# A change to a kernel

A Trainium2 kernel in raw Bass. Each change is traced through the code before it is run; then its result is given, and at the end why.

## The inputs

From the reference program:

~~~python
D_MODEL = 1024
BATCH = 1
SEQ = 512
DEPTH = 2
DEC_BATCH = 1
DEC_SEQ = 32
PAST_LEN = 1024
CHUNK = 64
N_EVEN = (DEPTH + 1) // 2
N_ODD = DEPTH // 2
D_A = D_MODEL // 2
D_B = D_MODEL // 2
CONV_A_WIDTH = 31
POOL_WINDOWS = (2, 4, 8, 16)
N_POOL_GROUPS = len(POOL_WINDOWS)
D_POOL_GROUP = D_B // N_POOL_GROUPS
POOL_BUF = max(POOL_WINDOWS) - 1
D_IN_EVEN = 2 * D_A + D_B
D_C = D_MODEL
CONV_C_WIDTH = 3
PEER_HEADS = 8
PEER_NKEYS = 128
PEER_EXPERTS = PEER_NKEYS * PEER_NKEYS
PEER_TOPK = 16
PEER_DQ = 256
PEER_DHALF = PEER_DQ // 2
PEER_BLOCK = 128
N_MOD = 6
EPS = 1e-6
kernel_name = 'hybrid_conv_pool_peer_stream_step'
~~~

The reference program's inputs, by name, type and shape:

~~~text
x_prompt: float32 [1, 512, 1024]
x_sample: float32 [1, 32, 1024]
state_conv_a: float32 [1, 1, 30, 512]
state_pool_b: float32 [1, 1, 15, 512]
state_conv_c: float32 [1, 1, 2, 1024]
c_prompt: float32 [1, 1024]
c_sample: float32 [1, 1024]
norm_mix_g: float32 [2, 1024]
norm_ffn_g: float32 [2, 1024]
w_ada: float32 [2, 1024, 6144]
b_ada: float32 [2, 6144]
w_in_even: float32 [1, 1024, 1536]
dw_a: float32 [1, 31, 512]
db_a: float32 [1, 512]
ln_a_g: float32 [1, 512]
ln_a_b: float32 [1, 512]
w_pool: float32 [1, 4, 128, 128]
pool_scale: float32 [1, 512]
w_out_even: float32 [1, 1024, 1024]
w_in_odd: float32 [1, 1024, 3072]
dw_c: float32 [1, 3, 1024]
w_out_odd: float32 [1, 1024, 1024]
peer_wq: float32 [2, 1024, 2048]
peer_k1: float32 [2, 8, 128, 128]
peer_k2: float32 [2, 8, 128, 128]
peer_u: float32 [2, 16384, 1024]
peer_v: float32 [2, 16384, 1024]
final_g: float32 [1024]
~~~

## The kernel

This version passes the check below. Parts that the changes do not touch are left out, as marked.

~~~python
from contextlib import ExitStack, contextmanager
import numpy as np
import concourse.bass as bass
from concourse import mybir
ALU = mybir.AluOpType
ACT = mybir.ActivationFunctionType
AX = mybir.AxisListType
F32 = mybir.dt.float32
U32 = mybir.dt.uint32
P = 128
D = 1024
KD = D // P
LAYERS = 2
NP_, NS_ = 512, 32
T = NP_ + NS_
HALF = T // 2
DA = 512
KA = DA // P
WA, WC = 31, 3
WINDOWS = (2, 4, 8, 16)
PB = max(WINDOWS) - 1
HEADS, NKEYS, TOPK = 8, 128, 16
NQ = 2 * HEADS
EPS = 1e-6
NEG = float(np.float32(-3.0e38))
SLOT = 4096
RING = 4
PAIRS = 4
GROUPS = NKEYS // 4
BODIES = GROUPS // 2
SUB = 8
STEP = 32
ADA_SLOTS, IN_SLOTS, OUT_SLOTS, Q_SLOTS = 12, (3, 6), 2, 4
FRONT = tuple(ADA_SLOTS + IN_SLOTS[l] + OUT_SLOTS + Q_SLOTS for l in range(LAYERS))
EA_PAD, EB_PAD, EC_PAD = WA - 1, PB, WC - 1
EA_W, EB_W, EC_W = T + 2 * EA_PAD, T + 2 * EB_PAD, T + 2 * EC_PAD
VECTORS = [("norm_mix_g", LAYERS * KD), ("norm_ffn_g", LAYERS * KD), ("b_ada", LAYERS * 6 * KD), ("db_a", KA),
           ("ln_a_g", KA), ("ln_a_b", KA), ("pool_scale", KA), ("final_g", KD), ("dw_a", KA * WA),
           ("dw_c", KD * WC), ("c", KD * 2)]
VEC_AT = {}
VEC_N = 0
# ... lines 42 to 44 left out
class Count:
    def __init__(self, n=0):
        self.n, self.turns = n, []
    def at(self, ahead=0):
        value = self.n + ahead
        for turn, per in self.turns:
            value = turn * per + value
        return value
    def over(self, by):
        value = self.n // by
        for turn, per in self.turns:
            value = turn * (per // by) + value
        return value
@contextmanager
def loop(eng, times, *steps):
    with eng.Fori(0, times) as turn:
        starts = [c.n for c, _ in steps]
        for c, per in steps:
            c.turns.append((turn, per))
        yield turn
        for (c, per), start in zip(steps, starts):
            c.turns.pop()
            assert c.n - start == per, (c.n - start, per)
            c.n = start + per * times
class Walk:
    def __init__(self):
        self.use, self.act, self.dve = Count(), Count(), Count()
    def take(self, reader, n=1):
        self.use.n += n
        (self.act if reader == "act" else self.dve).n += n
        return self.use.n - 1
    def steps(self, act=0, dve=0):
        return (self.use, act + dve), (self.act, act), (self.dve, dve)
def _schedule():
    use = act = 0
    last, gate_act, expert_use, expert_act = [], [], [], []
    for l in range(LAYERS):
# ... lines 82 to 93 left out
        act += NQ
        gate_act.append(act)
        use += 5 * 8 + (T // STEP) * 8
        act += 5 * 6 + (T // STEP) * 8
        expert_use.append(use)
        expert_act.append(act)
        for g in range(GROUPS):
            last += [use + 12 * g + 4, use + 12 * g + 12]
        use += 12 * GROUPS
        act += 4 * GROUPS
    return last, gate_act, expert_use, expert_act
LAST_USE, GATE_ACT, EXPERT_USE, EXPERT_ACT = _schedule()
TILE_LINKS = 11
def build(nc, xT, vectors, state_a, state_b, state_c, w_pool, keys, front_w, U, V,
          out_y, out_ap, out_as, out_bp, out_bs, out_cp, out_cs, gates_dram):
    with ExitStack() as ctx:
        def sb(name, shape, dt=F32):
            return ctx.enter_context(nc.sbuf_tensor(name, shape, dt))
        def sem(name):
            return ctx.enter_context(nc.semaphore(name))
        X = sb("X", [P, KD, T])
        H = sb("H", [P, KD, T])
        ACCF = sb("ACC", [P, KD * T])
        ACC = ACCF[:, :].rearrange("p (k t) -> p k t", k=KD)
        Z = ACC
        ring = sb("ring", [P, RING, SLOT])
# ... lines 120 to 127 left out
        mod = sb("mod", [P, LAYERS, 6 * KD, 2])
        scale = sb("scale", [P, LAYERS, 2, KD, 2])
        cact = sb("cact", [P, KD, 2])
        stat = sb("stat", [P, 3, T])
        carrier = sb("carrier", [P, 4])
        arena = sb("arena", [P, 18176])
        def part(at, *shape, dt=F32):
            n = int(np.prod(shape))
            assert at + n <= 18176, at + n
            v = arena[:, at:at + n]
            if dt is not F32:
                v = v.bitcast(dt)
            names = "abcd"[:len(shape)]
            if len(shape) > 1:
                sizes = {k: s for k, s in zip(names, shape)}
                v = v.rearrange(f"p ({' '.join(names)}) -> p {' '.join(names)}", **sizes)
            return v
        def vecs(name):
            at, n = VEC_AT[name]
            return vec[:, at:at + n]
        EA = part(0, KA, EA_W)
        EB = part(2416, KA, EB_W)
        CONV = part(4712, KA, EB_W)
        YC = part(7008, KA, T)
        SQ = part(9184, KA, T)
        PL = part(11360, KA, T)
        SG = part(13536, 2, T)
        PT = part(14624, 2, EB_W)
        BG = part(0, KD, T)
        EC = part(4352, KD, EC_W)
        YO = part(8736, KD, EC_W)
        QT = part(0, NQ, T)
        CAND = part(8704, HEADS, TOPK * TOPK)
        GG = part(8704, TOPK, P)
        ZAP = part(10752, HEADS, TOPK * TOPK)
        ZT = part(10752, NQ, NKEYS)
        GT = part(10752, TOPK, P)
        IT = part(12800, 2, P)
        BD = part(13056, SUB, HEADS, TOPK)
        O2 = part(14080, SUB, P)
        O1 = part(15104, 2, SUB, P)
        ROWS = part(17152, SUB, P)
        small = stat[:, :, :].rearrange("p a t -> p (a t)")
        V16 = small[:, 0:256].rearrange("p (h j k) -> p h j k", h=HEADS, j=2)
        I16 = small[:, 256:512].bitcast(U32).rearrange("p (h j k) -> p h j k", h=HEADS, j=2)
        IF = small[:, 512:768].rearrange("p (j h k) -> p j h k", j=2, h=HEADS)
        C8 = small[:, 768:896].rearrange("p (h k) -> p h k", h=HEADS)
        ZS = small[:, 896:904]
        RZ = small[:, 904:912]
        stage = ACCF[:, 0:4096].rearrange("p (s g t e) -> p s g t e", s=2, g=BODIES, t=16)
        GB = arena[:, 0:2 * T * 8]
        WT = part(8704, 2, 4, T)
        AG = part(13056, 2, T)
        PS = ctx.enter_context(nc.psum_tensor("PS", [P, PAIRS, 1024], F32))
        vec_in, x_in, state_in, pool_in, keys_in = (sem(x) for x in "vec_in x_in state_in pool_in keys_in".split())
        slot_in = [sem(f"slot_in{i}") for i in range(RING)]
        mm_done = sem("mm_done")
        act_read = sem("act_read")
        dve_read = sem("dve_read")
        consts_made, pads_made, c_in = sem("consts_made"), sem("pads_made"), sem("c_in")
        c_sigmoid, cact_ready, mod_ready = sem("c_sigmoid"), sem("cact_ready"), sem("mod_ready")
        x_ready, sq_ready, std_ready, xn_ready, h_ready = (sem(x) for x in "x_ready sq_ready std_ready xn_ready h_ready".split())
        glu_ready, pooled, conv_ready, centered, ln_sig, z_ready = (
            sem(x) for x in "glu_ready pooled conv_ready centered ln_sig z_ready".split())
        shifted, exped, gates_ready = sem("shifted"), sem("exped"), sem("gates_ready")
        bd_ready, o1_ready, o2_ready = sem("bd_ready"), sem("o1_ready"), sem("o2_ready")
        g_written = [sem(f"g_written{i}") for i in range(2)]
        g_in, w_ready, acc_zero = sem("g_in"), sem("w_ready"), sem("acc_zero")
        dve_step, pool_step, y_ready, y_out, state_out = (sem(x) for x in "dve_step pool_step y_ready y_out state_out".split())
        SEG = ((0, NP_, 0), (NP_, T, 1))
        mod_at = {"sh1": 0, "sc1": 1, "g1": 2, "sh2": 3, "sc2": 4, "g2": 5}
        CONSTS = 6
        NORM = (0, KD + KA, 2 * KD + KA, 3 * KD + KA, 4 * KD + KA)
        ORDER = ((1, 0), (1, 1), (2, 0), (1, 2), (2, 1), (1, 3), (2, 2), (2, 3))
        M1, M2 = (0, 1, 3, 5), (2, 4, 6, 7)
        STEPS = T // STEP
        def ps(u, n=T):
            return PS[:, u % PAIRS, 0:n]
        def ps_halves(u):
            return PS[:, u % PAIRS, :].rearrange("p (b c) -> p b c", b=2)[:, :, 0:HALF]
        block = ctx.enter_context(nc.Block())
        @block.sync
        def _(sp):
            n = 0
            def load(src, over=None):
                nonlocal n
                if over is None and n >= RING:
                    over = LAST_USE[n - RING]
                if over is not None:
                    sp.wait_ge(mm_done, over)
                sp.dma_start(ring[:, n % RING, :], src).then_inc(slot_in[n % RING], 16)
                n += 1
            sp.dma_start(vec[:, :], vectors).then_inc(vec_in, 16)
            sp.dma_start(X[:, :, :], xT).then_inc(x_in, 16)
            f = 0
            view = gates_dram.rearrange("p g t e -> g p (t e)")
            for s in range(2):
                sp.sem_inc(g_written[s], 16)
            for l in range(LAYERS):
                while f < sum(FRONT[:l + 1]):
                    load(front_w[f])
                    f += 1
                    if f == sum(FRONT[:l]) + ADA_SLOTS:
                        sp.dma_start(keyT[:, :, :], keys[l]).then_inc(keys_in, 16)
                for k in range(2):
                    load(U[l, k])
                    load(V[l, k])
                def spill(tile, step, bodies):
                    for s in range(2):
                        sp.wait_ge(act_read, step * 8 + tile * 38 + (GATE_ACT[l] + 6 + M2[2 * s + 1] + 1))
                        sp.dma_start(gates_dram[:, :, bass.ds(tile * P + step * STEP + 16 * s, 16), :],
                                     stage[:, s, :, :, :]).then_inc(g_written[s], 16)
                with sp.Fori(0, 4) as tile:
# ... lines 241 to 243 left out
                for s in range(2):
                    sp.wait_ge(g_written[s], 16 * ((l + 1) * STEPS + 1))
                sp.wait_ge(mm_done, EXPERT_USE[l])
                sp.wait_ge(act_read, EXPERT_ACT[l])
                for k in range(2):
                    if k:
                        sp.wait_ge(g_in, 16 * (l * BODIES + k))
                    sp.dma_start(GB[:, k * T * 8:(k + 1) * T * 8], view[k]).then_inc(g_in, 16)
                with sp.Fori(0, BODIES - 2) as turn:
                    start = n
                    for k in range(2):
                        load(U[l, bass.ds(turn * 2 + (2 + k), 1)].rearrange("o p n -> (o p) n"),
                             turn * 24 + (EXPERT_USE[l] + 12 * k + 4))
                        load(V[l, bass.ds(turn * 2 + (2 + k), 1)].rearrange("o p n -> (o p) n"),
                             turn * 24 + (EXPERT_USE[l] + 12 * k + 12))
                    n = start + 4 * (BODIES - 2)
                    sp.wait_ge(w_ready, turn * 8 + (l * NKEYS + 10))
                    sp.wait_ge(g_in, turn * 16 + 16 * (l * BODIES + 2))
                    sp.dma_start(GB[:, bass.ds((turn % 2) * (T * 8), T * 8)],
                                 view[bass.ds(turn + 2, 1)].rearrange("o p n -> (o p) n")).then_inc(g_in, 16)
                for k in range(2):
                    load(U[l, GROUPS - 2 + k])
                    load(V[l, GROUPS - 2 + k])
            for k in range(KD):
                sp.wait_ge(y_ready, k + 1)
                sp.dma_start(out_y[:, k, :], H[:, k, :]).then_inc(y_out, 16)
            sp.wait_ge(y_out, 16 * KD)
            sp.wait_ge(state_out, 16 * 6)
        @block.tensor
        def _(pe):
            w, slot, wts, sub = Walk(), Count(), Count(2), Count()
            last = [None] * PAIRS
            def begin(reader):
                pair = w.use.n % PAIRS
                if last[pair] is not None:
                    who, value = last[pair]
                    pe.wait_ge(act_read if who == "act" else dve_read, value)
                u = w.take(reader)
                last[pair] = (reader, (w.act if reader == "act" else w.dve).at())
                return u
            def drained():
                for who, count in ((act_read, w.act), (dve_read, w.dve)):
                    if count.n:
                        pe.wait_ge(who, count.at())
            def from_turn_before(reader):
                count = w.act if reader == "act" else w.dve
                for i in range(PAIRS):
                    last[(w.use.n + i) % PAIRS] = (reader, count.at(i - PAIRS + 1))
            def slot_ready():
                pe.wait_ge(slot_in[slot.n % RING], slot.over(RING) * 16 + 16)
                slot.n += 1
                return ring[:, (slot.n - 1) % RING, :]
            def project(slots, src, readers, ready):
                for s in range(slots):
                    wt = slot_ready()
                    for m in range(4):
                        u = begin(readers[4 * s + m])
                        for k in range(KD):
                            if s == 0 and m == 0:
                                ready(k)
                            for a, b, _ in SEG:
                                mm = pe.matmul(ps(u)[:, a:b], wt[:, k * 512 + m * P:k * 512 + (m + 1) * P], src[:, k, a:b],
                                               start=(k == 0), stop=(k == KD - 1))
                        mm.then_inc(mm_done, 1)
            def column_sums(src, chunks, semaphore, value, gap=0):
                u = begin("dve")
                for k in range(chunks):
                    pe.wait_ge(semaphore, value + k)
                    for a, b, s in SEG:
                        mm = pe.matmul(ps(u)[:, a:b], ones[:, :], src[:, k, a + s * gap:b + s * gap],
                                       start=(k == 0), stop=(k == chunks - 1))
                mm.then_inc(mm_done, 1)
            def ada_slots():
                for _ in range(4):
                    wt = slot_ready()
                    u = begin("dve")
                    for m in range(4):
                        for k in range(KD):
                            mm = pe.matmul(ps(u)[:, 2 * m:2 * m + 2], wt[:, k * 512 + m * P:k * 512 + (m + 1) * P],
                                           cact[:, k, :], start=(k == 0), stop=(k == KD - 1))
                    mm.then_inc(mm_done, 1)
            pe.wait_ge(consts_made, CONSTS)
            pe.wait_ge(cact_ready, 1)
            for l in range(LAYERS):
# ... lines 328 to 355 left out
                for t in range(5):
# ... lines 357 to 369 left out
                    for j in range(2):
                        u = begin("act")
                        pe.transpose(ps(u, P), IF[:, j, :, :].rearrange("p h k -> p (h k)"), ident[:, :]).then_inc(mm_done, 1)
                    drained()
                    with loop(pe, 4 if t < 4 else 1, *w.steps(act=8), (sub, 4)):
# ... lines 375 to 377 left out
                        for which, s in ORDER:
                            u = begin("act")
                            if which == 1:
                                pe.wait_ge(bd_ready, sub.at(s + 1))
                                pe.wait_ge(o2_ready, sub.at(s + 1))
                                for i in range(SUB):
                                    mm = pe.matmul(ps(u, 1024)[:, i * P:(i + 1) * P],
                                                   BD[:, i, :, :].rearrange("p h k -> p (h k)"), O2[:, i, :],
                                                   start=True, stop=True)
                            else:
                                pe.wait_ge(o1_ready, sub.at(s + 1))
                                pe.wait_ge(act_read, r_count[s])
                                for i in range(SUB):
                                    mm = pe.matmul(ps(u, 1024)[:, i * P:(i + 1) * P], ROWS[:, i, :], O1[:, s % 2, i, :],
                                                   start=True, stop=True)
                            mm.then_inc(mm_done, 1)
                        sub.n += 4
                    from_turn_before("act")
                drained()
                with loop(pe, BODIES, *w.steps(act=8, dve=16), (slot, 4), (wts, 8)):
                    from_turn_before("dve")
                    for grp in range(2):
                        wt = slot_ready()
                        for j in range(4):
                            u = begin("act")
                            for k in range(KD):
                                for half in range(2):
                                    mm = pe.matmul(ps_halves(u)[:, half, :], wt[:, k * 512 + j * P:k * 512 + (j + 1) * P],
                                                   H[:, k, half * HALF:(half + 1) * HALF], start=(k == 0), stop=(k == KD - 1))
                            mm.then_inc(mm_done, 1)
                        wt = slot_ready()
                        for c in range(KD):
                            u = begin("dve")
                            for j in range(4):
                                if c == 0:
                                    pe.wait_ge(w_ready, wts.at(j + 1))
                                for half in range(2):
                                    mm = pe.matmul(ps_halves(u)[:, half, :], wt[:, j * D + c * P:j * D + (c + 1) * P],
                                                   WT[:, grp, j, half * HALF:(half + 1) * HALF], start=(j == 0), stop=(j == 3))
                            mm.then_inc(mm_done, 1)
                        wts.n += 4
                from_turn_before("dve")
            column_sums(H, KD, sq_ready, NORM[4] + 1)
        @block.scalar
        def _(act):
            w, sub, body, wts = Walk(), Count(), Count(1), Count(2)
            def next_use():
                act.wait_ge(mm_done, w.use.at(1))
                return w.take("act")
            def squares(src, dst, chunks, semaphore, value):
                for k in range(chunks):
                    act.wait_ge(semaphore, value + k)
                    act.activation(dst[:, k, :], src[:, k, :], ACT.Square).then_inc(sq_ready, 1)
            def root():
                w.take("dve")
                act.wait_ge(dve_read, w.dve.at())
                act.activation(stat[:, 1, :], stat[:, 0, :], ACT.Sqrt).then_inc(std_ready, 1)
            def modulate(l, which):
                sh = mod_at["sh1" if which == 0 else "sh2"] * KD
                for k in range(KD):
                    act.wait_ge(xn_ready, NORM[2 * l + which] + k + 1)
                    for a, b, s in SEG:
                        ins = act.activation(H[:, k, a:b], H[:, k, a:b], ACT.Identity,
                                             scale=scale[:, l, which, k, s:s + 1], bias=mod[:, l, sh + k, s:s + 1])
                    ins.then_inc(h_ready, 1)
            def store_state(dst, src):
                act.dma_start(dst, src).then_inc(state_out, 16)
            act.dma_start(EA[:, :, EA_PAD + NP_:2 * EA_PAD + NP_], state_a).then_inc(state_in, 16)
            act.dma_start(EB[:, :, EB_PAD + NP_:2 * EB_PAD + NP_], state_b).then_inc(state_in, 16)
# ... lines 447 to 449 left out
            for l in range(LAYERS):
# ... lines 451 to 518 left out
                def tile_and_steps(t, steps):
                    before = w.use.at()
                    w.take("dve", 2)
                    act.wait_ge(shifted, t + 1)
                    flat = CAND.rearrange("p h k -> p (h k)")
                    act.activation(flat, flat, ACT.Exp).then_inc(exped, 1)
                    act.wait_ge(mm_done, before)
                    for j in range(4):
                        u = next_use()
                        act.copy(GT[:, 4 * j:4 * j + 4, :].rearrange("p a t -> p (a t)"), ps(u, 512)).then_inc(act_read, 1)
                    for j in range(2):
                        u = next_use()
                        act.copy(IT[:, j, :], ps(u, P)).then_inc(act_read, 1)
                    with loop(act, steps, *w.steps(act=8), (sub, 4), (body, 1)):
                        start = w.use.n
                        for which, s in ORDER:
                            if which == 1:
                                act.wait_ge(mm_done, w.use.at(start - w.use.n + (M2[s - 1] + 1 if s else 0)))
                                u = next_use()
                                act.copy(ROWS.rearrange("p t k -> p (t k)"), ps(u, 1024)).then_inc(act_read, 1)
                            else:
                                if s % 2 == 0:
                                    act.wait_ge(g_written[s // 2], body.at() * 16)
                                u = next_use()
                                dst = stage[:, s // 2, :, SUB * (s % 2):SUB * (s % 2) + SUB, :]
                                act.copy(dst, ps(u, 1024).rearrange("p (t g e) -> p g t e", t=SUB, e=8)).then_inc(act_read, 1)
                        sub.n += 4
                        body.n += 1
                with loop(act, 4, (w.use, 40), (w.act, 38), (w.dve, 2), (sub, 16), (body, 4)) as turn:
                    tile_and_steps(turn + 5 * l, 4)
                tile_and_steps(5 * l + 4, 1)
                act.wait_ge(o1_ready, sub.at())
                act.wait_ge(mm_done, w.use.at())
                with loop(act, BODIES, *w.steps(act=8, dve=16), (wts, 8)):
                    for grp in range(2):
                        for j in range(4):
                            u = next_use()
                            act.wait_ge(w_ready, wts.at(j - 1))
                            act.activation(AG[:, j % 2, :].rearrange("p (b c) -> p b c", b=2), ps_halves(u),
                                           ACT.Gelu_apprx_tanh).then_inc(act_read, 1)
                        wts.n += 4
                        w.take("dve", KD)
            squares(X, H, KD, x_ready, KD + 1)
            root()
        @block.gpsimd
        def _(pool):
            w, sub = Walk(), Count()
            steps = 0
            def link(ins):
                nonlocal steps
                steps += 1
                ins.then_inc(pool_step, 1)
                pool.wait_ge(pool_step, steps)
            pool.memset(ones[:, :], 1.0).then_inc(consts_made, 1)
            link(pool.memset(ident[:, :], 0.0))
# ... lines 574 to 587 left out
            for l in range(LAYERS):
# ... lines 589 to 619 left out
                w.take("act", NQ)
                def tile_and_steps(steps):
                    w.take("dve", 2)
                    w.take("act", 6)
                    transposed = w.act.at()
                    with loop(pool, steps, *w.steps(act=8), (sub, 4)) as turn:
                        pool.wait_ge(act_read, transposed)
                        for s in range(4):
                            tok = bass.ds(turn * STEP + SUB * s, SUB)
                            pool.wait_ge(mm_done, w.use.at(M1[s - 1] + 1 if s else -2))
                            pool.tensor_tensor(BD, GT[:, :, tok].rearrange("p a t -> p t a").unsqueeze(2)
                                               .to_broadcast([P, SUB, HEADS, TOPK]),
                                               head_mask[:, :].unsqueeze(1).unsqueeze(3).to_broadcast([P, SUB, HEADS, TOPK]),
                                               ALU.mult).then_inc(bd_ready, 1)
                        w.take("act", 8)
                        sub.n += 4
# ... lines 636 to 639 left out
                    pool.wait_ge(g_written[s], 16 * ((l + 1) * STEPS + 1))
                pool.memset(ACCF[:, :], 0.0).then_inc(acc_zero, 1)
                w.take("act", 8 * BODIES)
                w.take("dve", 16 * BODIES)
        @block.vector
        def _(dve):
            w, step, sub, wts = Walk(), Count(), Count(), Count()
            carried = [0]
            def next_use():
                dve.wait_ge(mm_done, w.use.at(1))
                return w.take("dve")
            def link(ins):
                ins.then_inc(dve_step, 1)
                step.n += 1
                settle(dve_step, step.at())
            def settle(semaphore, value):
                dve.wait_ge(semaphore, value)
                if not isinstance(value, int):
                    carried[0] += 1
                    dve.memset(carrier[:, carried[0] % 3:carried[0] % 3 + 1], 0.0)
            def inverse_root(n, width):
                u = next_use()
                dve.tensor_scalar(stat[:, 0, :], ps(u), 1.0 / width, EPS, ALU.mult, ALU.add).then_inc(dve_read, 1)
                dve.wait_ge(std_ready, n)
                link(dve.reciprocal(stat[:, 2, :], stat[:, 1, :]))
                link(dve.tensor_tensor(stat[:, 1, :], stat[:, 0, :], stat[:, 2, :], ALU.mult))
                link(dve.tensor_tensor(stat[:, 1, :], stat[:, 1, :], stat[:, 2, :], ALU.mult))
                link(dve.tensor_scalar(stat[:, 1, :], stat[:, 1, :], -0.5, 1.5, ALU.mult, ALU.add))
                link(dve.tensor_tensor(stat[:, 2, :], stat[:, 1, :], stat[:, 2, :], ALU.mult))
            def norm_x(n):
                inverse_root(n, D)
                for k in range(KD):
                    dve.tensor_tensor(H[:, k, :], X[:, k, :], stat[:, 2, :], ALU.mult).then_inc(xn_ready, 1)
            def residual(l, gate, experts):
                for k in range(KD):
                    u = None if experts else next_use()
                    for a, b, s in SEG:
                        y = ACC[:, k, a:b] if experts else ps(u)[:, a:b]
                        ins = dve.scalar_tensor_tensor(out=X[:, k, a:b], in0=y, scalar=mod[:, l, mod_at[gate] * KD + k, s:s + 1],
                                                       in1=X[:, k, a:b], op0=ALU.mult, op1=ALU.add)
                    ins.then_inc(x_ready if experts else dve_read, 1)
                dve.wait_ge(x_ready if experts else dve_read, KD * (l + 1) if experts else w.dve.at())
            for i in range(2):
                dve.memset(carrier[:, i:i + 1], 0.0).then_inc(w_ready, 1)
            dve.wait_ge(vec_in, 16)
            dve.wait_ge(c_sigmoid, 1)
            flat = cact[:, :, :].rearrange("p k s -> p (k s)")
            dve.tensor_tensor(flat, flat, vecs("c"), ALU.mult).then_inc(cact_ready, 1)
            dve.wait_ge(consts_made, CONSTS)
            dve.wait_ge(x_in, 16)
            for l in range(LAYERS):
# ... lines 691 to 698 left out
                dve.wait_ge(dve_read, w.dve.at())
                for which, (sc, g) in enumerate((("sc1", "norm_mix_g"), ("sc2", "norm_ffn_g"))):
                    at = mod_at[sc] * KD
                    gv = vecs(g)[:, l * KD:(l + 1) * KD].unsqueeze(2).to_broadcast([P, KD, 2])
                    link(dve.tensor_scalar(scale[:, l, which, :, :], mod[:, l, at:at + KD, :], 1.0, None, ALU.add))
                    ins = dve.tensor_tensor(scale[:, l, which, :, :], scale[:, l, which, :, :], gv, ALU.mult)
                ins.then_inc(mod_ready, 1)
                norm_x((1, 4)[l])
                if l == 0:
                    dve.wait_ge(state_in, 32)
                    w.take("act", KA)
                    for c in range(KA):
                        w.take("act")
                        dve.wait_ge(act_read, w.act.at())
                        for a, b, s in SEG:
                            o = EA_PAD * (1 + s)
# ... lines 715 to 719 left out
                    for i in range(WA):
                        for c in range(KA):
# ... lines 722 to 725 left out
                            else:
                                dve.wait_ge(dve_step, step.n - (KA - 1 if i < WA - 1 else KA - 1 - c))
                                ins = dve.scalar_tensor_tensor(out=CONV[:, c, :], in0=EA[:, c, i:i + wide], scalar=tap,
                                                               in1=CONV[:, c, :], op0=ALU.mult, op1=ALU.add)
# ... lines 730 to 781 left out
                def tile_and_steps(t, steps):
# ... lines 783 to 785 left out
                    def score(q):
                        return PS[:, uu[q // 8] % PAIRS, (q % 8) * P:(q % 8 + 1) * P]
                    def best(q, lo):
                        return V16[:, q // 2, q % 2, lo:lo + 8]
# ... lines 790 to 827 left out
                    for h in range(HEADS):
                        ins = dve.tensor_scalar(GG[:, :, h * TOPK:(h + 1) * TOPK], ZAP[:, h, :].rearrange("p (a b) -> p a b", a=TOPK),
                                                RZ[:, h:h + 1], None, ALU.mult)
                    ins.then_inc(gates_ready, 1)
                    w.take("act", 6)
                    transposed = w.act.at()
                    with loop(dve, steps, *w.steps(act=8), (sub, 4)) as turn:
                        dve.wait_ge(act_read, transposed)
                        for s in range(4):
                            tok = bass.ds(turn * STEP + SUB * s, SUB)
                            dve.wait_ge(mm_done, w.use.at(M1[s - 1] + 1 if s else -2))
                            dve.tensor_tensor(O2[:, :, :], iota[:, :].unsqueeze(1).to_broadcast([P, SUB, P]),
                                              IT[:, 1, tok].unsqueeze(2).to_broadcast([P, SUB, P]),
                                              ALU.is_equal).then_inc(o2_ready, 1)
                            dve.wait_ge(mm_done, w.use.at((-1, 0, 3, 5)[s]))
                            dve.tensor_tensor(O1[:, s % 2, :, :], iota[:, :].unsqueeze(1).to_broadcast([P, SUB, P]),
                                              IT[:, 0, tok].unsqueeze(2).to_broadcast([P, SUB, P]),
                                              ALU.is_equal).then_inc(o1_ready, 1)
                        w.take("act", 8)
                        sub.n += 4
                with loop(dve, 4, (w.use, 40), (w.act, 38), (w.dve, 2), (sub, 16), (step, TILE_LINKS)) as turn:
                    tile_and_steps(turn + 5 * l, 4)
                tile_and_steps(5 * l + 4, 1)
                dve.wait_ge(acc_zero, l + 1)
                with loop(dve, BODIES, *w.steps(act=8, dve=16), (wts, 8)) as turn:
                    dve.wait_ge(g_in, turn * 16 + 16 * (l * BODIES + 1))
                    g = GB[:, bass.ds((turn % 2) * (T * 8), T * 8)].rearrange("p (t e) -> p t e", e=8)
                    for grp in range(2):
                        dve.wait_ge(mm_done, w.use.at(-12))
                        for j in range(4):
                            w.take("act")
                            dve.wait_ge(act_read, w.act.at())
                            dve.tensor_tensor(WT[:, grp, j, :], AG[:, j % 2, :], g[:, :, 4 * grp + j], ALU.mult).then_inc(w_ready, 1)
                        wts.n += 4
                        for c in range(KD):
                            dve.wait_ge(dve_read, w.dve.at(1 - KD))
                            u = next_use()
                            acc = ACC[:, c, :].rearrange("p (b c) -> p b c", b=2)
                            dve.tensor_tensor(acc, ps_halves(u), acc, ALU.add).then_inc(dve_read, 1)
                dve.wait_ge(dve_read, w.dve.at())
                residual(l, "g2", True)
            inverse_root(6, D)
            for k in range(KD):
                dve.scalar_tensor_tensor(out=H[:, k, :], in0=X[:, k, :], scalar=vecs("final_g")[:, k:k + 1],
                                         in1=stat[:, 2, :], op0=ALU.mult, op1=ALU.mult).then_inc(y_ready, 1)
def kernel(**inputs):
    import concourse.bacc as _bacc
    from concourse.bass_utils import run_bass_kernel_spmd as _run
    x = {k: np.asarray(v) for k, v in inputs.items()}
    def chunks(a):
        n, f = a.shape
        return np.ascontiguousarray(a.T.reshape(f // P, P, n).transpose(1, 0, 2))
    def slots(wt):
        k, m = wt.shape
        return wt.reshape(k // P, P, m // 512, 512).transpose(2, 1, 0, 3).reshape(m // 512, P, SLOT)
    def u_slots(u):
        return u.reshape(GROUPS, 512, KD, P).transpose(0, 3, 2, 1).reshape(GROUPS, P, SLOT)
    def v_slots(v):
        return v.reshape(GROUPS, 4, P, D).transpose(0, 2, 1, 3).reshape(GROUPS, P, SLOT)
# ... lines 887 to 920 left out
    args = [nc.dram_tensor(k, v.shape, F32, kind="ExternalInput").ap() for k, v in arrays.items()]
    args += [nc.dram_tensor(k, shape, F32, kind="ExternalOutput").ap() for k, shape in outs.items()]
    args.append(nc.dram_tensor("gates_dram", (P, BODIES, T, 8), F32, kind="Internal").ap())
    build(nc, *args)
    r = _run(nc, [arrays], core_ids=[0]).results[0]
    def rows(a):
        a = np.asarray(a)
        return np.ascontiguousarray(a.transpose(2, 1, 0).reshape(a.shape[2], -1))
# ... lines 929 to 932 left out
~~~

## The check

Each version is built for the chip and then run in the instruction-level simulator with its race detector on. The run must end, and the outputs must be finite and agree with the reference within bounds. A version can fail by a data race, a semaphore race, a deadlock, NaN or inf, wrong values, a read of memory that it has not written, or a refusal by the build. The simulator fills memory that was never written with NaN and refuses most reads of bytes that still belong to an earlier tile. The race detector takes semaphore waits and drains, with what follows from them, as order. Queue order serves between TensorE's matmuls and transposes, except in the row-tile case below; on another engine it does not order a compute instruction's write after an earlier compute instruction's read, whatever the distance. It also counts as data races, when nothing orders them, two engines on one PSUM bank and 32-partition quadrant, reads included; two matmuls from different row tiles of one tiling mode into one bank and quadrant; and two Pool instructions in which different Q7 cores both read or both write the same 16 partitions, the cores being counted from each operand's start partition. A wait on an engine's compute instruction covers its earlier compute instructions. Most reads of SBUF or PSUM bytes last written under another tensor's name are refused, padding included.

## Change 1, to the kernel above

~~~diff
--- before.py
+++ after.py
@@ -6,6 +6,7 @@
 ACT = mybir.ActivationFunctionType
 AX = mybir.AxisListType
 F32 = mybir.dt.float32
+F16 = mybir.dt.float16
 U32 = mybir.dt.uint32
 P = 128
 D = 1024
@@ -26,6 +27,7 @@
 SLOT = 4096
 RING = 4
 PAIRS = 4
+U_SCALE, W_SCALE = 32.0, 16.0
 GROUPS = NKEYS // 4
 BODIES = GROUPS // 2
 SUB = 8
@@ -97,8 +99,6 @@
         act += 5 * 6 + (T // STEP) * 8
         expert_use.append(use)
         expert_act.append(act)
-        for g in range(GROUPS):
-            last += [use + 12 * g + 4, use + 12 * g + 12]
         use += 12 * GROUPS
         act += 4 * GROUPS
     return last, gate_act, expert_use, expert_act
@@ -175,9 +175,12 @@
         ZS = small[:, 896:904]
         RZ = small[:, 904:912]
         stage = ACCF[:, 0:4096].rearrange("p (s g t e) -> p s g t e", s=2, g=BODIES, t=16)
-        GB = arena[:, 0:2 * T * 8]
-        WT = part(8704, 2, 4, T)
-        AG = part(13056, 2, T)
+        H16 = part(0, KD * T).bitcast(F16).rearrange("p (s k t) -> p s k t", s=2, k=KD)
+        GB = arena[:, 4352:4352 + 2 * T * 8]
+        WT = part(13056, 2 * 4 * T).bitcast(F16).rearrange("p (g s j t) -> p g s j t", g=2, s=2, j=4)
+        AG = stat[:, 0:2, :]
+        raw = {"U": ring[:, 0, :], "V": ring[:, 1, :]}
+        parts = {x: ring[:, 2 + i, :].bitcast(F16).rearrange("p (s n) -> p s n", s=2) for i, x in enumerate("UV")}
         PS = ctx.enter_context(nc.psum_tensor("PS", [P, PAIRS, 1024], F32))
         vec_in, x_in, state_in, pool_in, keys_in = (sem(x) for x in "vec_in x_in state_in pool_in keys_in".split())
         slot_in = [sem(f"slot_in{i}") for i in range(RING)]
@@ -192,6 +195,10 @@
         shifted, exped, gates_ready = sem("shifted"), sem("exped"), sem("gates_ready")
         bd_ready, o1_ready, o2_ready = sem("bd_ready"), sem("o1_ready"), sem("o2_ready")
         g_written = [sem(f"g_written{i}") for i in range(2)]
+        raw_in = {x: sem(f"{x}_in") for x in "UV"}
+        high_made = {x: sem(f"{x}_high_made") for x in "UV"}
+        split = {x: sem(f"{x}_split") for x in "UV"}
+        h_high, h_split, wf_ready, w_high = sem("h_high"), sem("h_split"), sem("wf_ready"), sem("w_high")
         g_in, w_ready, acc_zero = sem("g_in"), sem("w_ready"), sem("acc_zero")
         dve_step, pool_step, y_ready, y_out, state_out = (sem(x) for x in "dve_step pool_step y_ready y_out state_out".split())
         SEG = ((0, NP_, 0), (NP_, T, 1))
@@ -201,6 +208,7 @@
         ORDER = ((1, 0), (1, 1), (2, 0), (1, 2), (2, 1), (1, 3), (2, 2), (2, 3))
         M1, M2 = (0, 1, 3, 5), (2, 4, 6, 7)
         STEPS = T // STEP
+        PASSES = ((0, 0), (0, 1), (1, 0))
         def ps(u, n=T):
             return PS[:, u % PAIRS, 0:n]
         def ps_halves(u):
@@ -208,15 +216,16 @@
         block = ctx.enter_context(nc.Block())
         @block.sync
         def _(sp):
-            n = 0
-            def load(src, over=None):
-                nonlocal n
-                if over is None and n >= RING:
-                    over = LAST_USE[n - RING]
-                if over is not None:
-                    sp.wait_ge(mm_done, over)
-                sp.dma_start(ring[:, n % RING, :], src).then_inc(slot_in[n % RING], 16)
-                n += 1
+            def load(f):
+                if f == FRONT[0] + (-FRONT[0]) % RING or f == FRONT[0] + (1 - FRONT[0]) % RING:
+                    sp.wait_ge(split["UV"[f % RING]], GROUPS)
+                elif FRONT[0] <= f < FRONT[0] + RING:
+                    sp.wait_ge(mm_done, EXPERT_USE[0] + 12 * GROUPS)
+                elif f >= RING:
+                    sp.wait_ge(mm_done, LAST_USE[f - RING])
+                sp.dma_start(ring[:, f % RING, :], front_w[f]).then_inc(slot_in[f % RING], 16)
+            def load_raw(x, src):
+                sp.dma_start(raw[x], src).then_inc(raw_in[x], 16)
             sp.dma_start(vec[:, :], vectors).then_inc(vec_in, 16)
             sp.dma_start(X[:, :, :], xT).then_inc(x_in, 16)
             f = 0
@@ -225,13 +234,13 @@
                 sp.sem_inc(g_written[s], 16)
             for l in range(LAYERS):
                 while f < sum(FRONT[:l + 1]):
-                    load(front_w[f])
+                    load(f)
                     f += 1
                     if f == sum(FRONT[:l]) + ADA_SLOTS:
                         sp.dma_start(keyT[:, :, :], keys[l]).then_inc(keys_in, 16)
-                for k in range(2):
-                    load(U[l, k])
-                    load(V[l, k])
+                for i, x in enumerate("UV"):
+                    sp.wait_ge(mm_done, LAST_USE[max(k for k in range(f) if k % RING == i)])
+                    load_raw(x, (U, V)[i][l, 0])
                 def spill(tile, step, bodies):
                     for s in range(2):
                         sp.wait_ge(act_read, step * 8 + tile * 38 + (GATE_ACT[l] + 6 + M2[2 * s + 1] + 1))
@@ -249,21 +258,22 @@
                     if k:
                         sp.wait_ge(g_in, 16 * (l * BODIES + k))
                     sp.dma_start(GB[:, k * T * 8:(k + 1) * T * 8], view[k]).then_inc(g_in, 16)
-                with sp.Fori(0, BODIES - 2) as turn:
-                    start = n
-                    for k in range(2):
-                        load(U[l, bass.ds(turn * 2 + (2 + k), 1)].rearrange("o p n -> (o p) n"),
-                             turn * 24 + (EXPERT_USE[l] + 12 * k + 4))
-                        load(V[l, bass.ds(turn * 2 + (2 + k), 1)].rearrange("o p n -> (o p) n"),
-                             turn * 24 + (EXPERT_USE[l] + 12 * k + 12))
-                    n = start + 4 * (BODIES - 2)
-                    sp.wait_ge(w_ready, turn * 8 + (l * NKEYS + 10))
-                    sp.wait_ge(g_in, turn * 16 + 16 * (l * BODIES + 2))
-                    sp.dma_start(GB[:, bass.ds((turn % 2) * (T * 8), T * 8)],
-                                 view[bass.ds(turn + 2, 1)].rearrange("o p n -> (o p) n")).then_inc(g_in, 16)
-                for k in range(2):
-                    load(U[l, GROUPS - 2 + k])
-                    load(V[l, GROUPS - 2 + k])
+                def groups(body, n):
+                    for k in range(n):
+                        for x, src in (("U", U), ("V", V)):
+                            sp.wait_ge(split[x], body * 2 + (l * GROUPS + k + 1))
+                            if isinstance(body, int):
+                                load_raw(x, src[l, 2 * body + k + 1])
+                            else:
+                                load_raw(x, src[l, bass.ds(body * 2 + (k + 1), 1)].rearrange("o p n -> (o p) n"))
+                with sp.Fori(0, BODIES - 2) as body:
+                    groups(body, 2)
+                    sp.wait_ge(w_ready, body * 8 + (l * NKEYS + 10))
+                    sp.wait_ge(g_in, body * 16 + 16 * (l * BODIES + 2))
+                    sp.dma_start(GB[:, bass.ds((body % 2) * (T * 8), T * 8)],
+                                 view[bass.ds(body + 2, 1)].rearrange("o p n -> (o p) n")).then_inc(g_in, 16)
+                groups(BODIES - 2, 2)
+                groups(BODIES - 1, 1)
             for k in range(KD):
                 sp.wait_ge(y_ready, k + 1)
                 sp.dma_start(out_y[:, k, :], H[:, k, :]).then_inc(y_out, 16)
@@ -271,7 +281,7 @@
             sp.wait_ge(state_out, 16 * 6)
         @block.tensor
         def _(pe):
-            w, slot, wts, sub = Walk(), Count(), Count(2), Count()
+            w, slot, wts, sub, group = Walk(), Count(), Count(2), Count(), Count()
             last = [None] * PAIRS
             def begin(reader):
                 pair = w.use.n % PAIRS
@@ -394,33 +404,39 @@
                         sub.n += 4
                     from_turn_before("act")
                 drained()
-                with loop(pe, BODIES, *w.steps(act=8, dve=16), (slot, 4), (wts, 8)):
+                pe.wait_ge(h_split, KD * (l + 1))
+                with loop(pe, BODIES, *w.steps(act=8, dve=16), (group, 2), (wts, 8)):
                     from_turn_before("dve")
                     for grp in range(2):
-                        wt = slot_ready()
+                        pe.wait_ge(split["U"], group.at(1))
                         for j in range(4):
                             u = begin("act")
                             for k in range(KD):
-                                for half in range(2):
-                                    mm = pe.matmul(ps_halves(u)[:, half, :], wt[:, k * 512 + j * P:k * 512 + (j + 1) * P],
-                                                   H[:, k, half * HALF:(half + 1) * HALF], start=(k == 0), stop=(k == KD - 1))
+                                for n, (pu, ph) in enumerate(PASSES):
+                                    for half in range(2):
+                                        mm = pe.matmul(ps_halves(u)[:, half, :], parts["U"][:, pu, k * 512 + j * P:k * 512 + (j + 1) * P],
+                                                       H16[:, ph, k, half * HALF:(half + 1) * HALF],
+                                                       start=(k == n == 0), stop=(k == KD - 1 and n == 2))
                             mm.then_inc(mm_done, 1)
-                        wt = slot_ready()
+                        pe.wait_ge(split["V"], group.at(1))
                         for c in range(KD):
                             u = begin("dve")
                             for j in range(4):
                                 if c == 0:
                                     pe.wait_ge(w_ready, wts.at(j + 1))
-                                for half in range(2):
-                                    mm = pe.matmul(ps_halves(u)[:, half, :], wt[:, j * D + c * P:j * D + (c + 1) * P],
-                                                   WT[:, grp, j, half * HALF:(half + 1) * HALF], start=(j == 0), stop=(j == 3))
+                                for n, (pv, pw) in enumerate(PASSES):
+                                    for half in range(2):
+                                        mm = pe.matmul(ps_halves(u)[:, half, :], parts["V"][:, pv, j * D + c * P:j * D + (c + 1) * P],
+                                                       WT[:, grp, pw, j, half * HALF:(half + 1) * HALF],
+                                                       start=(j == n == 0), stop=(j == 3 and n == 2))
                             mm.then_inc(mm_done, 1)
                         wts.n += 4
+                        group.n += 1
                 from_turn_before("dve")
             column_sums(H, KD, sq_ready, NORM[4] + 1)
         @block.scalar
         def _(act):
-            w, sub, body, wts = Walk(), Count(), Count(1), Count(2)
+            w, sub, body, wts, group = Walk(), Count(), Count(1), Count(2), Count()
             def next_use():
                 act.wait_ge(mm_done, w.use.at(1))
                 return w.take("act")
@@ -546,18 +562,33 @@
                         body.n += 1
                 with loop(act, 4, (w.use, 40), (w.act, 38), (w.dve, 2), (sub, 16), (body, 4)) as turn:
                     tile_and_steps(turn + 5 * l, 4)
+                act.wait_ge(mm_done, w.use.at(2))
+                for k in range(KD):
+                    act.copy(H16[:, 0, k, :], H[:, k, :]).then_inc(h_high, 1)
                 tile_and_steps(5 * l + 4, 1)
-                act.wait_ge(o1_ready, sub.at())
+                def high(x, ahead, scale):
+                    act.wait_ge(raw_in[x], group.at(1 + ahead) * 16)
+                    act.wait_ge(mm_done, w.use.at())
+                    act.activation(parts[x][:, 0, :], raw[x], ACT.Copy, scale=scale).then_inc(high_made[x], 1)
                 act.wait_ge(mm_done, w.use.at())
-                with loop(act, BODIES, *w.steps(act=8, dve=16), (wts, 8)):
+                act.wait_ge(gates_ready, 5 * (l + 1))
+                high("U", 0, U_SCALE)
+                def expert_body(groups_ahead):
                     for grp in range(2):
+                        high("V", 0, 1.0)
                         for j in range(4):
                             u = next_use()
                             act.wait_ge(w_ready, wts.at(j - 1))
                             act.activation(AG[:, j % 2, :].rearrange("p (b c) -> p b c", b=2), ps_halves(u),
-                                           ACT.Gelu_apprx_tanh).then_inc(act_read, 1)
+                                           ACT.Gelu_apprx_tanh, scale=1.0 / U_SCALE).then_inc(act_read, 1)
                         wts.n += 4
+                        if grp < groups_ahead:
+                            high("U", 1, U_SCALE)
                         w.take("dve", KD)
+                        group.n += 1
+                with loop(act, BODIES - 1, *w.steps(act=8, dve=16), (wts, 8), (group, 2)):
+                    expert_body(2)
+                expert_body(1)
             squares(X, H, KD, x_ready, KD + 1)
             root()
         @block.gpsimd
@@ -643,7 +674,7 @@
                 w.take("dve", 16 * BODIES)
         @block.vector
         def _(dve):
-            w, step, sub, wts = Walk(), Count(), Count(), Count()
+            w, step, sub, group, wf = Walk(), Count(), Count(), Count(), Count()
             carried = [0]
             def next_use():
                 dve.wait_ge(mm_done, w.use.at(1))
@@ -702,7 +733,10 @@
                     gv = vecs(g)[:, l * KD:(l + 1) * KD].unsqueeze(2).to_broadcast([P, KD, 2])
                     link(dve.tensor_scalar(scale[:, l, which, :, :], mod[:, l, at:at + KD, :], 1.0, None, ALU.add))
                     ins = dve.tensor_tensor(scale[:, l, which, :, :], scale[:, l, which, :, :], gv, ALU.mult)
-                ins.then_inc(mod_ready, 1)
+                at = mod_at["g2"] * KD
+                link(ins)
+                dve.tensor_scalar(mod[:, l, at:at + KD, :], mod[:, l, at:at + KD, :], 1.0 / W_SCALE, None,
+                                  ALU.mult).then_inc(mod_ready, 1)
                 norm_x((1, 4)[l])
                 if l == 0:
                     dve.wait_ge(state_in, 32)
@@ -848,22 +882,44 @@
                 with loop(dve, 4, (w.use, 40), (w.act, 38), (w.dve, 2), (sub, 16), (step, TILE_LINKS)) as turn:
                     tile_and_steps(turn + 5 * l, 4)
                 tile_and_steps(5 * l + 4, 1)
+                for k in range(KD):
+                    dve.wait_ge(h_high, l * KD + k + 1)
+                    dve.tensor_tensor(H16[:, 1, k, :], H[:, k, :], H16[:, 0, k, :], ALU.subtract).then_inc(h_split, 1)
                 dve.wait_ge(acc_zero, l + 1)
-                with loop(dve, BODIES, *w.steps(act=8, dve=16), (wts, 8)) as turn:
+                def low(x, ahead, scale):
+                    dve.wait_ge(high_made[x], group.at(1 + ahead))
+                    dve.scalar_tensor_tensor(out=parts[x][:, 1, :], in0=raw[x], scalar=scale, in1=parts[x][:, 0, :],
+                                             op0=ALU.mult, op1=ALU.subtract).then_inc(split[x], 1)
+                low("U", 0, U_SCALE)
+                def expert_body(turn, groups_ahead):
                     dve.wait_ge(g_in, turn * 16 + 16 * (l * BODIES + 1))
-                    g = GB[:, bass.ds((turn % 2) * (T * 8), T * 8)].rearrange("p (t e) -> p t e", e=8)
+                    g = (GB[:, bass.ds((turn % 2) * (T * 8), T * 8)] if not isinstance(turn, int) else
+                         GB[:, (turn % 2) * (T * 8):(turn % 2 + 1) * (T * 8)]).rearrange("p (t e) -> p t e", e=8)
                     for grp in range(2):
+                        low("V", 0, 1.0)
                         dve.wait_ge(mm_done, w.use.at(-12))
                         for j in range(4):
                             w.take("act")
                             dve.wait_ge(act_read, w.act.at())
-                            dve.tensor_tensor(WT[:, grp, j, :], AG[:, j % 2, :], g[:, :, 4 * grp + j], ALU.mult).then_inc(w_ready, 1)
-                        wts.n += 4
+                            wf.n += 1
+                            ag = AG[:, j % 2, :]
+                            dve.tensor_tensor(ag, ag, g[:, :, 4 * grp + j], ALU.mult).then_inc(wf_ready, 1)
+                            dve.wait_ge(wf_ready, wf.at())
+                            dve.tensor_scalar(WT[:, grp, 0, j, :], ag, W_SCALE, None, ALU.mult).then_inc(w_high, 1)
+                            dve.wait_ge(w_high, wf.at())
+                            dve.scalar_tensor_tensor(out=WT[:, grp, 1, j, :], in0=ag, scalar=W_SCALE, in1=WT[:, grp, 0, j, :],
+                                                     op0=ALU.mult, op1=ALU.subtract).then_inc(w_ready, 1)
+                        if grp < groups_ahead:
+                            low("U", 1, U_SCALE)
+                        group.n += 1
                         for c in range(KD):
                             dve.wait_ge(dve_read, w.dve.at(1 - KD))
                             u = next_use()
                             acc = ACC[:, c, :].rearrange("p (b c) -> p b c", b=2)
                             dve.tensor_tensor(acc, ps_halves(u), acc, ALU.add).then_inc(dve_read, 1)
+                with loop(dve, BODIES - 1, *w.steps(act=8, dve=16), (wf, 8), (group, 2)) as turn:
+                    expert_body(turn, 2)
+                expert_body(BODIES - 1, 1)
                 dve.wait_ge(dve_read, w.dve.at())
                 residual(l, "g2", True)
             inverse_root(6, D)
~~~

### Trace

1. Hunks in order.
- `F16`, `U_SCALE`=32, `W_SCALE`=16, `PASSES` added.
- `_schedule`: expert entries leave `last`, so `LAST_USE` is indexed by front slot f.
- Layout: `H16` arena 0..4352, `GB` 4352..13056, `WT` 13056..17408 (f16), `AG` in `stat[:, 0:2]`, `raw` ring slots 0,1, `parts` slots 2,3.
- New semaphores `raw_in`, `high_made`, `split`, `h_high`, `h_split`, `wf_ready`, `w_high`.
- SP: `load(f)`, `load_raw`, `groups`.
- PE: three f16 passes per product, waits on `h_split`, `split`.
- ACT: `H16` high copies, `high`, `o1_ready` wait replaced by `gates_ready`, last body peeled.
- DVE: g2 scaled by 1/16, `H16` low half, `low`, three ops per j.

2. Numbers. `FRONT` = (21, 24), f runs 0..44. Write E for `EXPERT_USE[l]`; group g has U uses E+12g+1..+4 and V uses +5..+12 in `mm_done` counts. PE's `slot` now counts front slots only, and `slot_in[f % 4]` gets 16 per load: f=21 is the sixth load of slot 1, PE waits 21//4·16+16 = 96. These agree. Space: 17408 ≤ 18176. `H16` 4352 words = 8704 f16 = 2·8·544; `WT` likewise 2·2·4·544; `parts` 8192 f16 = 2·4096.

3. `load(f)` at the layer boundary. First branch: 21+(-21)%4 = 24 (slot 0, "U") and 21+(1-21)%4 = 21 (slot 1, "V"), each waiting `split` ≥ 32, the last DVE read of `raw`, which follows `high_made`. f=22, 23 wait `mm_done` ≥ E+384, the last PE use of `parts`. f=25 waits `LAST_USE[21]`. First `load_raw`: layer 0 waits `LAST_USE[20]`, `[17]`; layer 1 `[44]`, `[41]`. The front entries of `last` are in the part of `_schedule` left out. Each slot overwrite has its wait.

4. Counts per layer. Raw loads: group 0, then 14 turns (1..28), `groups(14,2)` (29, 30), `groups(15,1)` (31): 32 each. Loading group 2b+k+1 waits `split` ≥ 32l+2b+k+1, the split of the group before, so one DMA per `raw_in` is in flight. ACT `high("U")`: 1+15·2+1 = 32, `high("V")` 32; DVE `low` the same. At l=1, g=0: `raw_in` ≥ 33·16, `high_made` ≥ 33, PE `split` ≥ 33. No count disagrees.

5. Can `high` overwrite `parts` under a reader? `high("V",0)` waits `w.use.at()` = E+12g: all V matmuls of g-1. `high("U",1)` waits E+12g+4: U matmuls of g, which waited `split["U"]` ≥ g+1, so DVE's read of the high half is covered too. DVE's earlier read of `parts["V"][:,0]` is covered by PE's wait on `split["V"]`. `low` writes the low half after `high_made`, inheriting these waits. The first `high("U",0)` follows `mm_done` ≥ E, past every front read of slots 2, 3.

6. Deadlock? Group g: PE U(g) needs `low("U")` from the group before. ACT: `high V`, four Gelus, `high U(g+1)`. DVE: `low V(g)`, four W, `low U(g+1)`, eight accumulates. `low U(g+1)` needs raw U(g+1), released by `split["U"]` ≥ g+1, already posted; SP issues it before waiting `split["V"]` ≥ g+1, posted by `low V(g)`. PE V(g) c=4 needs the c=0 accumulate, which comes after `low U(g+1)`; that needs only U(g) matmuls and Gelus. Gelu j=2 waits for W j=0, after `low V(g)`, whose `high V` precedes it on ACT. SP turn b ends on `w_ready` ≥ 8b+10, the last W of group 2b+1, whose raw V was issued inside that turn. No cycle forms.

7. `H16` high over `QT` (0..8704). After four turns `w.use.at(2)` is the two score uses of tile 4 (`w.take("dve", 2)`), so PE has finished with `QT`; ACT's own `QT` writes precede those matmuls. The score matmuls are in left-out PE lines. `H` was last written by `modulate`, ordered through `h_ready` and `mm_done`. Layer 1 overwrites follow `drained()` and later uses. DVE's low half waits `h_high` ≥ 8l+k+1; PE waits `h_split` ≥ 8(l+1). Later writes of `H` by ACT `squares` wait `x_ready`. Nothing is open here.

8. `GB` now covers `CAND`/`GG`, `ZAP`/`GT`, `IT` (12800..13056). First load: `sp.wait_ge(mm_done, EXPERT_USE[l])` and `act_read` ≥ `EXPERT_ACT[l]`. Pool's last `GT` read posts `bd_ready`, DVE's last `IT` reads post `o2_ready`, `o1_ready`; the step matmuls wait on each, including (2,3) on `o1_ready` `sub.at(4)`. Refill for body b+2 waits `w_ready` ≥ 8b+10+128l, after the last `g` read of body b. The removed `o1_ready` wait on ACT is thus implied by `mm_done` ≥ E.

9. `WT` over `BD`, `O2`, `O1`, `ROWS`. DVE's first write follows `act_read` of Gelu 0, which follows U matmuls after `drained()`. Rewrites: `dve.wait_ge(mm_done, w.use.at(-12))` = V matmuls of g-2 done, the same `grp` buffer. For g=0 the value is E-12, already met.

10. `AG` in `stat` words 0..1088, over `V16`, `I16`, `IF`, `C8`, `ZS`, `RZ`. ACT waits `gates_ready` ≥ 5(l+1), DVE's last `RZ` read, and `mm_done` ≥ E for the `IF` transposes. All views share the name `stat`. Ring of two: Gelu n waits `w_ready` ≥ n+1; with two initial increments that is W n-2 finished, the last reader of `ag`. DVE chain: write `ag`, wait `wf_ready`, write high, wait `w_high`, write low; the third op reads `ag` behind both waits. The Trainium skill page "VectorE: DVE Perf Modes" warns that same-engine read-after-write needs a semaphore; each has one. DVE's in-place write of `ag` at n follows its read at n-2 through Gelu n.

11. Return of `stat` to the norm: `inverse_root` writes `stat[:,0]` after `next_use()`, a PE use later than the V matmuls that waited `w_ready` for all four j of group 31. ACT's `Sqrt` into `stat[:,1]` waits `dve_read`. Both are ordered.

12. g2 scaling. `link(ins)` adds one `dve_step` per layer and `step.n` follows; one wait covers both `scale` products. The in-place scale follows `dve.wait_ge(dve_read, w.dve.at())`, and is read many links later. `mod_ready` still rises once per layer. The left-out lines 691 to 698 write `mod`.

13. Legality and values. Matmul operands are both f16, output fp32, 272 columns inside one bank; `start=(k == n == 0)` fires once per half, each half its own bank. f16 offsets are even (544, 272). f16 writes go to SBUF only. `ACT.Copy` takes an immediate scale. Scales cancel: Gelu `scale=1/32`, g2/16. Dropped low·low terms are about 2^-22 relative; V unscaled has a subnormal low half, absolute error near 3e-8 per element. Overflow needs |32U|, |16W|, |H| or |V| above 65504; input magnitudes are not printed. Whether the builder asks for consent to f16 outputs, or limits registers in the longer loops, the Trainium skill does not say.

14. Weighing. Every new access has an ordering wait, counts balance at 32 per layer, and no cycle appeared. The riskiest access is the Gelu write into `AG` over `stat`, closed by `act.wait_ge(gates_ready, 5 * (l + 1))` and `act.wait_ge(w_ready, wts.at(j - 1))`. The residual risk is a build refusal over f16 or registers, then a race in left-out lines. The version is expected to pass.

Verdict before the run: it passes the check (chance of passing: 66 in 100).

### Result

The version passed the check.

## Why change 1 passed

A near version failed with a data race:

~~~text
RaceCondition: Single-core race (core 0)
WRITE(stat) without proper synchronization with prior op READ(stat) which is DVE instruction #1058, but this WRITE is only synchronized with DVE instructions through #1057.
Prior Instruction I-8366 : DVE TensorScalarPtr wait:S[w_high]>=R[DVE_tmp_8361] out=[dt.float16@arena_set+28288:[[36352, 128], [1, 544]]] in=[dt.float32@stat_set+1088:[[1632, 128], [1, 544]], 16, dt.float16@arena_set+26112:[[36352, 128], [1, 544]]] op0=AluOpType.mult reverse0=False op1=AluOpType.subtract reverse1=False apply_transpose=False is_tensor_scalar_addr=False is_scalar_tensor_tensor=True is_tensor_tensor_scan=False negate_second_output=False  update:S[w_ready]++1
[cut]
~~~

From that version to this one:

~~~diff
--- before.py
+++ after.py
@@ -180,5 +180,4 @@
         WT = part(13056, 2 * 4 * T).bitcast(F16).rearrange("p (g s j t) -> p g s j t", g=2, s=2, j=4)
         AG = stat[:, 0:2, :]
-        WF = stat[:, 2, :]
         raw = {"U": ring[:, 0, :], "V": ring[:, 1, :]}
         parts = {x: ring[:, 2 + i, :].bitcast(F16).rearrange("p (s n) -> p s n", s=2) for i, x in enumerate("UV")}
@@ -904,9 +903,10 @@
                             dve.wait_ge(act_read, w.act.at())
                             wf.n += 1
-                            dve.tensor_tensor(WF, AG[:, j % 2, :], g[:, :, 4 * grp + j], ALU.mult).then_inc(wf_ready, 1)
+                            ag = AG[:, j % 2, :]
+                            dve.tensor_tensor(ag, ag, g[:, :, 4 * grp + j], ALU.mult).then_inc(wf_ready, 1)
                             dve.wait_ge(wf_ready, wf.at())
-                            dve.tensor_scalar(WT[:, grp, 0, j, :], WF, W_SCALE, None, ALU.mult).then_inc(w_high, 1)
+                            dve.tensor_scalar(WT[:, grp, 0, j, :], ag, W_SCALE, None, ALU.mult).then_inc(w_high, 1)
                             dve.wait_ge(w_high, wf.at())
-                            dve.scalar_tensor_tensor(out=WT[:, grp, 1, j, :], in0=WF, scalar=W_SCALE, in1=WT[:, grp, 0, j, :],
+                            dve.scalar_tensor_tensor(out=WT[:, grp, 1, j, :], in0=ag, scalar=W_SCALE, in1=WT[:, grp, 0, j, :],
                                                      op0=ALU.mult, op1=ALU.subtract).then_inc(w_ready, 1)
                         if grp < groups_ahead:
~~~

The weak spot is reuse of the buffer holding gate times Gelu. The deciding rule comes from the check's description, and the message applies it: off TensorE, queue order does not order a compute instruction's write after an earlier compute instruction's read.

In the near version one buffer, `WF = stat[:, 2, :]` (2·544 = `stat_set+1088`), served every j. I-8366 is the `scalar_tensor_tensor` reading it; its output offset 28288 = 26112 + 4·544 is the low half of `WT` for grp 0, j 0. The message is cut before it names the write; in the printed loop the only writer of those bytes is `tensor_tensor(WF, ...)`, next at j 1. VectorE's last wait on its own work was `w_high` (#1057), and Gelu 1 needs `w_ready` ≥ 2, met by the two initial increments, so nothing covered #1058.

The passing version keeps that read, now on `ag = AG[:, j % 2, :]`, and still posts `w_ready`. The next writer of those bytes is Gelu n, behind `act.wait_ge(w_ready, wts.at(j - 1))` = n+1, meaning product n-2 has finished. VectorE's in-place write follows that Gelu through `dve.wait_ge(act_read, w.act.at())`.

The Trainium skill page "VectorE: DVE Perf Modes" measures stale same-engine read-after-write; it does not say whether this write-after-read harms a chip. Neither version on a chip: not run.

The trace in hindsight. The forecast was right. Step 10 decided it: Gelu n waits `w_ready` ≥ n+1, and the in-place write of `ag` follows the read at n-2 through that Gelu. Step 14 named the closing wait. Step 8 omitted that `GB` also covers `QT` words 4352..8704, which the same `mm_done` wait protects. Steps 3 (`LAST_USE` entries), 7 (score matmuls, `h_ready` waits) and 12 (writes of `mod`) rested on left-out lines. The pass settles step 13's doubts: the build accepts the f16 outputs and longer loops, and f16 error and range stay within bounds for these inputs.

To carry over. When a change puts a multi-step VectorE chain through a scratch buffer inside a loop, find the wait that orders the next trip's write after this trip's last read; waits inside the chain stop one instruction short. The order can come through another engine that waits on the last reader's semaphore.
